# Start-up zero fill of the PSUM area that holds the first adaLN modulation rows

A Trainium2 kernel in raw Bass, reviewed for correctness before it was run.

## The reference

~~~python
import math
import jax, jax.numpy as jnp
from jax import lax
import numpy as np
D_MODEL = 2048
BATCH = 1
SEQ = 256
DEPTH = 2
D_FOURIER = D_MODEL // 2
FOURIER_GROUPS = 8
FOURIER_GROUP_DIM = D_FOURIER // FOURIER_GROUPS
V_HEAD_DIM = 128
D_ATTN = D_MODEL // 2
N_HEADS = D_ATTN // V_HEAD_DIM
QK_NOPE_DIM = 128
QK_ROPE_DIM = 64
QK_HEAD_DIM = QK_NOPE_DIM + QK_ROPE_DIM
Q_LORA_RANK = D_MODEL // 4
KV_LORA_RANK = D_MODEL // 8
D_MIX = D_FOURIER + D_ATTN
IN_SPLITS = (D_FOURIER, D_FOURIER, Q_LORA_RANK, KV_LORA_RANK, QK_ROPE_DIM, D_ATTN)
D_IN = sum(IN_SPLITS)
ROPE_THETA = 10000.0
Q_BLOCK = 128
NORM_EPS = 1e-6
DEEPNORM_ALPHA = (2 * DEPTH) ** 0.25
DEEPNORM_BETA = (8 * DEPTH) ** -0.25
def _layernorm(x, g=None, b=None):
    xf = x.astype(jnp.float32)
    mu = jnp.mean(xf, axis=-1, keepdims=True)
    var = jnp.mean(jnp.square(xf - mu), axis=-1, keepdims=True)
    y = (xf - mu) * lax.rsqrt(var + NORM_EPS)
    if g is not None:
        y = y * g.astype(jnp.float32) + b.astype(jnp.float32)
    return y.astype(x.dtype)
def _rmsnorm(x, g):
    xf = x.astype(jnp.float32)
    y = xf * lax.rsqrt(jnp.mean(jnp.square(xf), axis=-1, keepdims=True) + NORM_EPS)
    return (y * g.astype(jnp.float32)).astype(x.dtype)
def _rope_tables(positions, dtype):
    inv_freq = ROPE_THETA ** (-jnp.arange(0, QK_ROPE_DIM, 2, dtype=jnp.float32) / QK_ROPE_DIM)
    ang = positions.astype(jnp.float32)[..., None] * inv_freq
    return jnp.cos(ang).astype(dtype), jnp.sin(ang).astype(dtype)
def _apply_rope(x, cos, sin):
    x1, x2 = jnp.split(x, 2, axis=-1)
    return jnp.concatenate([x1 * cos - x2 * sin, x2 * cos + x1 * sin], axis=-1)
def _fourier_mix(u, w_fmix):
    B, S, _ = u.shape
    ug = u.reshape(B, S, FOURIER_GROUPS, FOURIER_GROUP_DIM).astype(jnp.float32)
    f = jnp.real(jnp.fft.fftn(ug, axes=(1, 3), norm="ortho")).astype(u.dtype)
    y = jnp.einsum("bsgc,gcd->bsgd", f, w_fmix)
    return y.reshape(B, S, D_FOURIER)
def _mla_attention(q_nope, q_rope, k_nope, k_rope, v):
    B, S, H, _ = q_nope.shape
    nb = S // Q_BLOCK
    scale = 1.0 / math.sqrt(QK_HEAD_DIM)
    qn = q_nope.reshape(B, nb, Q_BLOCK, H, QK_NOPE_DIM).transpose(1, 0, 2, 3, 4)
    qr = q_rope.reshape(B, nb, Q_BLOCK, H, QK_ROPE_DIM).transpose(1, 0, 2, 3, 4)
    def block(args):
        qn_b, qr_b = args
        s = (jnp.einsum("bqhd,bkhd->bhqk", qn_b, k_nope)
             + jnp.einsum("bqhr,bkr->bhqk", qr_b, k_rope)).astype(jnp.float32) * scale
        p = jax.nn.softmax(s, axis=-1).astype(v.dtype)
        return jnp.einsum("bhqk,bkhd->bqhd", p, v)
    o = lax.map(block, (qn, qr))
    return o.transpose(1, 0, 2, 3, 4).reshape(B, S, H * V_HEAD_DIM)
def first_inputs(seed: int = 0) -> dict:
    key = jax.random.key(seed)
    ks = jax.random.split(key, 16)
    f32 = jnp.float32
    x = jax.random.normal(ks[0], (BATCH, SEQ, D_MODEL), f32)
    c = jax.random.normal(ks[1], (BATCH, D_MODEL), f32)
    offs = jax.random.randint(ks[2], (BATCH, 1), 0, SEQ, dtype=jnp.int32)
    positions = (jnp.arange(SEQ, dtype=jnp.int32)[None, :] + offs).astype(jnp.int32)
    w_ada = jax.random.normal(ks[3], (DEPTH, D_MODEL, 3 * D_MODEL), f32) * D_MODEL ** -0.5
    b_ada = 0.02 * jax.random.normal(ks[4], (DEPTH, 3 * D_MODEL), f32)
    w_in = jax.random.normal(ks[5], (DEPTH, D_MODEL, D_IN), f32) * D_MODEL ** -0.5
    q_norm = 1.0 + 0.02 * jax.random.normal(ks[6], (DEPTH, Q_LORA_RANK), f32)
    w_q_b = jax.random.normal(ks[7], (DEPTH, Q_LORA_RANK, N_HEADS * QK_HEAD_DIM), f32) * Q_LORA_RANK ** -0.5
    kv_norm = 1.0 + 0.02 * jax.random.normal(ks[8], (DEPTH, KV_LORA_RANK), f32)
    w_kv_b = jax.random.normal(ks[9], (DEPTH, KV_LORA_RANK, N_HEADS * (QK_NOPE_DIM + V_HEAD_DIM)), f32) * KV_LORA_RANK ** -0.5
    w_fmix = jax.random.normal(ks[10], (DEPTH, FOURIER_GROUPS, FOURIER_GROUP_DIM, FOURIER_GROUP_DIM), f32) * FOURIER_GROUP_DIM ** -0.5
    w_out = jax.random.normal(ks[11], (DEPTH, D_MIX, D_MODEL), f32) * (D_MIX ** -0.5 * DEEPNORM_BETA)
    ln_g = 1.0 + 0.02 * jax.random.normal(ks[12], (DEPTH, D_MODEL), f32)
    ln_b = 0.02 * jax.random.normal(ks[13], (DEPTH, D_MODEL), f32)
    return {"x": x, "c": c, "positions": positions, "w_ada": w_ada, "b_ada": b_ada,
            "w_in": w_in, "q_norm": q_norm, "w_q_b": w_q_b, "kv_norm": kv_norm,
            "w_kv_b": w_kv_b, "w_fmix": w_fmix, "w_out": w_out, "ln_g": ln_g, "ln_b": ln_b}
def first_block(x, c, positions, w_ada, b_ada, w_in, q_norm, w_q_b, kv_norm, w_kv_b,
              w_fmix, w_out, ln_g, ln_b):
    B, S, D = x.shape
    cos, sin = _rope_tables(positions, x.dtype)
    cos_q, sin_q = cos[:, :, None, :], sin[:, :, None, :]
    c_act = jax.nn.silu(c)
    split_pts = list(np.cumsum(IN_SPLITS)[:-1])
    for l in range(DEPTH):
        mod = c_act @ w_ada[l] + b_ada[l]
        shift, scale, gate = jnp.split(mod, 3, axis=-1)
        h = _layernorm(x) * (1.0 + scale[:, None, :]) + shift[:, None, :]
        p = h @ w_in[l]
        u_f, z_f, cq, ckv, k_r, z_a = jnp.split(p, split_pts, axis=-1)
        y_f = _fourier_mix(u_f, w_fmix[l]) * jax.nn.silu(z_f)
        q = (_rmsnorm(cq, q_norm[l]) @ w_q_b[l]).reshape(B, S, N_HEADS, QK_HEAD_DIM)
        q_nope, q_rope = q[..., :QK_NOPE_DIM], _apply_rope(q[..., QK_NOPE_DIM:], cos_q, sin_q)
        kv = (_rmsnorm(ckv, kv_norm[l]) @ w_kv_b[l]).reshape(B, S, N_HEADS, QK_NOPE_DIM + V_HEAD_DIM)
        k_nope, v = kv[..., :QK_NOPE_DIM], kv[..., QK_NOPE_DIM:]
        k_rope = _apply_rope(k_r, cos, sin)
        y_a = _mla_attention(q_nope, q_rope, k_nope, k_rope, v) * jax.nn.silu(z_a)
        y = jnp.concatenate([y_f, y_a], axis=-1) @ w_out[l]
        x = _layernorm(DEEPNORM_ALPHA * x + gate[:, None, :] * y, ln_g[l], ln_b[l])
    return x
DEPTH_2 = 1
N_META = 16
POOL_WIDTH = D_MODEL // 2
POOL_WINDOWS = (2, 4, 8, 16)
N_POOL_GROUPS = len(POOL_WINDOWS)
POOL_GROUP_DIM = POOL_WIDTH // N_POOL_GROUPS
CONV_WIDTH = D_MODEL // 2
CONV_KERNEL = 31
D_FF = 4 * D_MODEL
IN_COLS = POOL_WIDTH + 2 * CONV_WIDTH + 2 * D_MODEL
RMS_EPS = 1e-6
LN_EPS = 1e-5
def rms_norm(x, g):
    xf = x.astype(jnp.float32)
    y = xf * lax.rsqrt(jnp.mean(xf * xf, axis=-1, keepdims=True) + RMS_EPS)
    return (y * g.astype(jnp.float32)).astype(x.dtype)
def layer_norm(x, g, b):
    xf = x.astype(jnp.float32)
    mu = jnp.mean(xf, axis=-1, keepdims=True)
    var = jnp.mean(jnp.square(xf - mu), axis=-1, keepdims=True)
    y = (xf - mu) * lax.rsqrt(var + LN_EPS)
    return (y * g.astype(jnp.float32) + b.astype(jnp.float32)).astype(x.dtype)
def causal_multiscale_pool(z, w_grp, scale):
    B, L, _ = z.shape
    zf = z.astype(jnp.float32).reshape(B, L, N_POOL_GROUPS, POOL_GROUP_DIM)
    cs = jnp.cumsum(zf, axis=1)
    pos = jnp.arange(L)
    means = []
    for g, w in enumerate(POOL_WINDOWS):
        csg = cs[:, :, g]
        lag = jnp.pad(csg[:, : L - w], ((0, 0), (w, 0), (0, 0)))
        cnt = jnp.minimum(pos + 1, w).astype(jnp.float32)[None, :, None]
        means.append((csg - lag) / cnt)
    pooled = jnp.stack(means, axis=2)
    d = (pooled - zf).astype(z.dtype)
    y = jnp.einsum('blgc,gcd->blgd', d, w_grp).reshape(B, L, POOL_WIDTH)
    return y * scale
def conformer_conv(v, gate, w_dw, b_dw, ln_g, ln_b):
    a = v * jax.nn.sigmoid(gate)
    c = lax.conv_general_dilated(
        a, w_dw[:, None, :], window_strides=(1,),
        padding=[(CONV_KERNEL - 1, 0)],
        dimension_numbers=('NWC', 'WIO', 'NWC'),
        feature_group_count=CONV_WIDTH) + b_dw
    return jax.nn.silu(layer_norm(c, ln_g, ln_b))
def second_inputs(seed: int = 0) -> dict:
    key = jax.random.key(seed)
    ks = jax.random.split(key, 24)
    f32 = jnp.float32
    n = lambda k, shape, s: jax.random.normal(k, shape, f32) * s
    gain = lambda k, shape: 1.0 + 0.05 * jax.random.normal(k, shape, f32)
    return {
        "x": jax.random.normal(ks[0], (BATCH, SEQ, D_MODEL), f32),
        "meta": n(ks[1], (N_META, D_MODEL), 1.0),
        "g_pre_mix": gain(ks[2], (DEPTH_2, D_MODEL)),
        "w_in": n(ks[3], (DEPTH_2, D_MODEL, IN_COLS), D_MODEL ** -0.5),
        "w_pool_grp": n(ks[4], (DEPTH_2, N_POOL_GROUPS, POOL_GROUP_DIM, POOL_GROUP_DIM), POOL_GROUP_DIM ** -0.5),
        "pool_scale": gain(ks[5], (DEPTH_2, POOL_WIDTH)),
        "w_pool_out": n(ks[6], (DEPTH_2, POOL_WIDTH, D_MODEL), POOL_WIDTH ** -0.5),
        "w_dw": n(ks[7], (DEPTH_2, CONV_KERNEL, CONV_WIDTH), CONV_KERNEL ** -0.5),
        "b_dw": n(ks[8], (DEPTH_2, CONV_WIDTH), 0.02),
        "conv_ln_g": gain(ks[9], (DEPTH_2, CONV_WIDTH)),
        "conv_ln_b": n(ks[10], (DEPTH_2, CONV_WIDTH), 0.02),
        "w_conv_out": n(ks[11], (DEPTH_2, CONV_WIDTH, D_MODEL), CONV_WIDTH ** -0.5),
        "w_o": n(ks[12], (DEPTH_2, D_MODEL, D_MODEL), D_MODEL ** -0.5),
        "g_post_mix": gain(ks[13], (DEPTH_2, D_MODEL)),
        "g_pre_mlp": gain(ks[14], (DEPTH_2, D_MODEL)),
        "w_up": n(ks[15], (DEPTH_2, D_MODEL, D_FF), D_MODEL ** -0.5),
        "w_down": n(ks[16], (DEPTH_2, D_FF, D_MODEL), D_FF ** -0.5),
        "g_post_mlp": gain(ks[17], (DEPTH_2, D_MODEL)),
    }
def second_block(x, meta, g_pre_mix, w_in, w_pool_grp, pool_scale, w_pool_out,
              w_dw, b_dw, conv_ln_g, conv_ln_b, w_conv_out, w_o, g_post_mix,
              g_pre_mlp, w_up, w_down, g_post_mlp):
    B = x.shape[0]
    meta_b = jnp.broadcast_to(meta[None].astype(x.dtype), (B, N_META, D_MODEL))
    h = jnp.concatenate([meta_b, x], axis=1)
    splits = np.cumsum([POOL_WIDTH, CONV_WIDTH, CONV_WIDTH, D_MODEL]).tolist()
    for l in range(DEPTH_2):
        u = rms_norm(h, g_pre_mix[l])
        proj = u @ w_in[l]
        z_pool, v_conv, g_conv, gate_a, gate_b = jnp.split(proj, splits, axis=-1)
        y_a = causal_multiscale_pool(z_pool, w_pool_grp[l], pool_scale[l]) @ w_pool_out[l]
        y_b = conformer_conv(v_conv, g_conv, w_dw[l], b_dw[l],
                             conv_ln_g[l], conv_ln_b[l]) @ w_conv_out[l]
        m = jax.nn.sigmoid(gate_a) * y_a + jax.nn.sigmoid(gate_b) * y_b
        h = h + rms_norm(m @ w_o[l], g_post_mix[l])
        u = rms_norm(h, g_pre_mlp[l])
        f = jnp.square(jax.nn.relu(u @ w_up[l])) @ w_down[l]
        h = h + rms_norm(f, g_post_mlp[l])
    return h[:, N_META:]
def setup_inputs(seed=0):
    out = dict(first_inputs(seed))
    for name, value in second_inputs(seed + 1).items():
        if name != "x":
            out[name + "_2"] = value
    return out
def reference(
    x, c, positions, w_ada, b_ada, w_in, q_norm, w_q_b, kv_norm, w_kv_b, w_fmix, w_out, ln_g,
    ln_b, meta_2, g_pre_mix_2, w_in_2, w_pool_grp_2, pool_scale_2, w_pool_out_2, w_dw_2, b_dw_2,
    conv_ln_g_2, conv_ln_b_2, w_conv_out_2, w_o_2, g_post_mix_2, g_pre_mlp_2, w_up_2, w_down_2,
    g_post_mlp_2,
):
    x = first_block(
        x, c, positions, w_ada, b_ada, w_in, q_norm, w_q_b, kv_norm, w_kv_b, w_fmix, w_out,
        ln_g, ln_b,
    )
    return second_block(
        x, meta_2, g_pre_mix_2, w_in_2, w_pool_grp_2, pool_scale_2, w_pool_out_2, w_dw_2,
        b_dw_2, conv_ln_g_2, conv_ln_b_2, w_conv_out_2, w_o_2, g_post_mix_2, g_pre_mlp_2,
        w_up_2, w_down_2, g_post_mlp_2,
    )
_drawn_inputs = setup_inputs
def setup_inputs(seed=0):
    import zlib
    import numpy as np
    out = dict(_drawn_inputs(seed))
    spreads = {}
    factors = {'b_ada': 6.314,
     'q_norm': 8.0,
     'w_q_b': 3.469,
     'kv_norm': 8.0,
     'b_dw_2': 3.34,
     'conv_ln_b_2': 6.497}
    for name, (base, spread) in spreads.items():
        noise = np.random.default_rng([zlib.crc32(name.encode()), seed]).standard_normal(out[name].shape)
        drawn = base * np.exp(spread * noise) if base else spread * noise
        out[name] = __import__('jax').numpy.asarray(drawn.astype(out[name].dtype))
    for name, factor in factors.items():
        out[name] = (out[name] * factor).astype(out[name].dtype)
    return out
~~~

## The kernel before

This version read memory that it had not written, or went out of bounds:

~~~text
RuntimeError: Attempt to read data for psum tensor ps (id: 1) accessed memory that's partially uninitialized
~~~

Parts that the change does not touch are left out, as marked.

~~~python
from contextlib import ExitStack, contextmanager
import numpy as np
import concourse.bass as bass
from concourse import mybir
F32 = mybir.dt.float32
F32R = mybir.dt.float32r
I32 = mybir.dt.int32
ALU = mybir.AluOpType
ACT = mybir.ActivationFunctionType
AX = mybir.AxisListType
P = 128
T = 256
META = 16
TM = T + META
D = 2048
KT = D // P
DEPTH = 2
HEADS = 8
GROUPS = 8
ROPE = 64
QT = 512 // P
CT = 256 // P
LAT = QT + CT + 1
CONV = 1024 // P
TAPS = 31
WINDOWS = (2, 4, 8, 16)
FF_BLOCKS = 8192 // D
ALPHA = (2 * DEPTH) ** 0.25
SM_SCALE = 1.0 / float(np.sqrt(192.0))
CH = 16 * P
HALF = CH // 2
RAW = 3
FIRST = 8
L_FMIX = FIRST
L_DFT = FIRST + 1
L_FOUR = FIRST + 1
L_HEAD = L_FOUR + 2 * GROUPS
L_OUT = L_HEAD + 2 * HEADS
PER_LAYER = L_OUT + KT
B2_MIX = DEPTH * PER_LAYER
MIX = 5
# ... lines 42 to 45 left out
CHUNKS = B2_FF + 2 * KT * FF_BLOCKS
ADA = 3 * DEPTH * KT
ADA0 = 2 * KT
VECTORS = (("c", KT), ("b_ada", 2 * DEPTH * KT), ("q_norm", DEPTH * QT), ("kv_norm", DEPTH * CT),
# ... lines 50 to 52 left out
COL = {}
NV = 0
# ... lines 55 to 57 left out
NC_ = 2 * P + 3
BLK = 512
CW_BANKS = (0, 2, 3, 1)
R_GATE, R_LNG, R_LNB, R_MIX, R_MLP = 0, DEPTH, 2 * DEPTH, 3 * DEPTH, 3 * DEPTH + 1
# ... lines 62 to 80 left out
def build(nc, stream, ada0, ada, vectors, rows, taps, consts, positions, x, meta, out):
    with ExitStack() as ctx:
        def sb(name, cols, dt=F32):
            return ctx.enter_context(nc.sbuf_tensor(name, [P, cols], dt))
        def sem(name):
            return ctx.enter_context(nc.semaphore(name))
# ... lines 87 to 90 left out
        X = sb("X", 2 * D)
# ... lines 92 to 116 left out
        ps = ctx.enter_context(nc.psum_tensor("ps", [P, 8 * 512], F32))
        def bank(b, a=0, n=T):
            return ps[:, b * 512 + a:b * 512 + a + n]
        def two_tiles(t, i):
            return t[:, i * 2 * TM:(i + 1) * 2 * TM].rearrange("p (k t) -> p k t", k=2)[:, :, META:TM]
# ... lines 122 to 189 left out
        small = sem("small")
        ones_set, c_tanh, c_ready = sem("ones_set"), sem("c_tanh"), sem("c_ready")
        quarter_set = sem("quarter_set")
        rope_arg, rope_sin = sem("rope_arg"), sem("rope_sin")
# ... lines 194 to 229 left out
        SMALL = 3 * 16
        NORM = {n: i for i, n in enumerate(("meta", "lat0", "lat1", "conv"))}
        TOK = {n: i for i, n in enumerate(("pre0", "post0", "post0b", "pre1", "pre1b", "post1", "post1b", "mix", "mixb",
# ... lines 233 to 312 left out
        def _(pe):
# ... lines 314 to 431 left out
            def ada_chunk(c):
# ... lines 433 to 436 left out
                for k in range(4):
                    at = KT + 4 * s + k
                    o = pe.matmul(ps[32 * k:32 * k + 1, 2 * 512:3 * 512], csil[:, at:at + 1],
                                  ada0_slot(c % 3)[:, k * 512:(k + 1) * 512], start=s == 0, stop=s == 3)
                o.then_inc(ada0_used, 1)
            def turn_row(r):
# ... lines 443 to 450 left out
                o.then_inc(col_ps, 1)
            pe.wait_ge(ones_set, 1)
            pe.wait_ge(c_ready, 1)
            for c in range(ADA0):
# ... lines 455 to 472 left out
            for l in range(DEPTH):
                G = l * PER_LAYER
# ... lines 475 to 733 left out
        def _(ac):
# ... lines 735 to 791 left out
            for l in range(DEPTH):
                G = l * PER_LAYER
# ... lines 794 to 959 left out
                if i >= 2:
                    ac.wait_ge(cm_sum, i - 1)
                ac.activation(sc[:, (i % 2) * 2 * T:(i % 2 + 1) * 2 * T], conv_out[:, 2 * i * T:(2 * i + 2) * T],
                              ACT.Square).then_inc(cm_sq, 1)
            def gate_b(i, b, first=False):
                g, g0 = B2_GATE + 4 * i + b, B2_GATE + b
                ac.wait_ge(weights_used, g + 1)
                if not first:
                    ac.wait_ge(gt_done, 2 * i)
                ac.activation(sc[:, b * T:(b + 1) * T], bank(3 + b), ACT.Tanh, scale=0.5).then_inc(gt_tanh, 1)
                after(g, g0)
            def branches(i, b):
                g, g0 = B2_GATE + 4 * i + 2 + b, B2_GATE + b
                ac.wait_ge(weights_used, g + 1)
                after(g, g0)
            ac.wait_ge(cm_fold, 1)
            gate_b(0, 0, True)
            rstd("conv")
            for k in range(CONV + 2):
                if k < CONV:
                    ac.wait_ge(cn_y, k + 1)
                    ac.activation(cn_buf(k), conv_out[:, k * T:(k + 1) * T], ACT.Tanh, scale=0.5).then_inc(cn_tanh, 1)
                if k >= 2:
                    ac.wait_ge(cn_mul, k - 1)
                    ac.activation(y_hi[:, (k - 2) * T:(k - 1) * T], conv_out[:, (k - 2) * T:(k - 1) * T],
                                  ACT.Copy, scale=0.5).then_inc(cn_h, 1)
                if k == 3:
                    gate_b(0, 1, True)
            branches(0, 0)
            branches(0, 1)
            with ac.Fori(1, KT // 2 - 1) as i:
                for b in range(2):
                    gate_b(i, b)
                for b in range(2):
                    branches(i, b)
            last = KT // 2 - 1
            for b in range(2):
                gate_b(last, b)
            for i in range(KT // 2):
                if i == 3:
                    branches(last, 0)
                if i == last:
                    branches(last, 1)
                ac.wait_ge(gt_done, 2 * i + 2)
                to = a_hi[:, i * 2 * TM:(i + 1) * 2 * TM].rearrange("p (k t) -> p k t", k=2)[:, :, META:TM]
                ac.activation(to, wide[:, i * 2 * T:(i + 1) * 2 * T].rearrange("p (k t) -> p k t", k=2),
                              ACT.Copy, scale=0.5).then_inc(mm_h, 1)
            def wo_square(j, t):
                if t:
                    ac.wait_ge(weights_used, B2_WO + 4 * j + 4)
                else:
                    ac.wait_ge(first_tok, TOK0["wo"] + j + 1)
                if j:
                    ac.wait_ge(wo_sq, 2 * j + t - 1)
                ac.activation(sc[:, t * BLK:(t + 1) * BLK], bank(wo_bank(j, t), 0, BLK), ACT.Square,
                              accum_out=sums(t, j, 1)).then_inc(wo_sq, 1)
            ac.activation(stat[:, 0:1], ones[:, 0:1], ACT.Sqrt)
            for c in range(15):
                after(B2_WO + c, B2_WO + c)
                if c % 4 == 3:
                    wo_square(c // 4, 0)
                    wo_square(c // 4, 1)
            wo_square(3, 0)
            root("wo", 0, 1e-6, scale=1.0 / D)
            wo_square(3, 1)
            root("wob", 1, 1e-6, scale=1.0 / D)
            after(B2_WO + 15, B2_WO + 15)
            for q in range(4):
                scaled(3, q, "g_pre_mlp")
            def up(f, i, b, first):
                m = 16 * f + 2 * i + b
                g = B2_FF + 32 * f + 2 * i + b
                ac.wait_ge(weights_used, g + 1)
                if not first:
                    ac.wait_ge(f_lo, m - 1)
                ac.activation(sc[:, b * T:(b + 1) * T], bank(b), ACT.Relu).then_inc(f_relu, 1)
                ac.wait_ge(f_relu, m + 1)
                ac.activation(y_hi[:, bass.ds((2 * i + b) * T, T)], sc[:, b * T:(b + 1) * T], ACT.Square)\
                    .then_inc(f_hi, 1)
                after(g, B2_FF + b)
            def down(f, last=False):
                for c in range(14 if last else 16):
                    g = B2_FF + KT + 32 * f + c
                    ac.wait_ge(weights_used, g + 1)
                    after(g, B2_FF + c)
                    if last and c % 4 == 3:
                        square_f(c // 4, 0)
                        square_f(c // 4, 1)
            def square_f(j, t):
                ac.wait_ge(f_acc, 8 * (FF_BLOCKS - 1) + 2 * j + t + 1)
                if j:
                    ac.wait_ge(f_osq, 2 * j + t - 1)
                ac.activation(sc[:, t * BLK:(t + 1) * BLK], wide[:, t * D + j * BLK:t * D + (j + 1) * BLK], ACT.Square,
                              accum_out=sums(t, j, 1)).then_inc(f_osq, 1)
            for b in range(2):
                up(0, 0, b, True)
                ac.activation(wide[:, b * D:(b + 1) * D], X[:, b * D:(b + 1) * D], ACT.Square,
                              accum_out=var(b)).then_inc(h_sq, 1)
            with ac.Fori(1, KT // 2) as i:
                for b in range(2):
                    up(0, i, b, False)
            down(0)
            with ac.Fori(1, FF_BLOCKS - 1) as f:
                with ac.Fori(0, KT // 2) as i:
                    for b in range(2):
                        up(f, i, b, False)
                down(f)
            f = FF_BLOCKS - 1
            with ac.Fori(0, KT // 2) as i:
                for b in range(2):
                    up(f, i, b, False)
            down(f, True)
            square_f(3, 0)
            root("out", 0, floor_(0), scale=1.0 / D)
            square_f(3, 1)
            root("outb", 1, floor_(1), scale=1.0 / D)
        @block.vector
        def _(ve):
            own = Chain(ve, dve)
            def split(g, slot, dft=False, halves=range(2)):
                n = HALF // 2 if dft else HALF
                for h in halves:
                    ve.wait_ge(hi_ready, 2 * g + h + 1)
                    if dft:
                        to, hi = dft_lo[:, h * n:(h + 1) * n], dft_hi[:, h * n:(h + 1) * n]
                    else:
                        s = slice(slot * CH + h * n, slot * CH + (h + 1) * n)
                        to, hi = w_lo[:, s], w_hi[:, s]
                    ve.tensor_tensor(to, raw[:, bass.ds((g % RAW) * CH + h * n, n)], hi.bitcast(F32),
                                     ALU.subtract).then_inc(lo_ready, 1)
            def after(g, base):
                split(g + 2, slot_of(base + 2))
            def sub_hi(out_, exact, hi):
                return ve.tensor_tensor(out_, exact, hi.bitcast(F32), ALU.subtract)
            def over_tokens(t, k):
                return t.unsqueeze(1).to_broadcast([P, k, T])
            def tiles(t, k):
                return t.rearrange("p (k t) -> p k t", k=k)
            def add_ada(a, par):
                ve.wait_ge(ada_landed[par], 8 * (a - par) + (16 - 8 * ADA0))
                if not (isinstance(a, int) and a == ADA0):
                    ve.wait_ge(ada_step, a - ADA0)
                ve.scalar_tensor_tensor(out=ada_acc, in0=ada_ring[:, par * CH:(par + 1) * CH],
                                        scalar=csil[:, bass.ds(KT + a % KT, 1)], in1=ada_acc,
                                        op0=ALU.mult, op1=ALU.add).then_inc(ada_step, 1)
            def clear_ada(r):
                if r > 2:
                    ve.wait_ge(ada_summed, r - 2)
                ve.memset(ada_acc, 0.0).then_inc(ada_clear, 1)
                ve.wait_ge(ada_clear, r - 1)
            def read_mod(r):
                ve.wait_ge(ada_summed, r - 1)
                at = (r - r // 3) * KT
                ve.scalar_tensor_tensor(out=mod[:, at:at + KT], in0=bank(7, 0, KT),
                                        scalar=1.0 if r % 3 == 1 else 0.0, in1=v("b_ada", at, KT),
                                        op0=ALU.add, op1=ALU.add).then_inc(mod_ready, 1)
                clear_ada(r + 1)
            def read_gate(l):
                r = 3 * l + 2
                ve.wait_ge(grow_in, 16 * (l + 1))
                ve.wait_ge(ada_summed, r - 1)
                for b in range(4):
                    s = slice(b * BLK, (b + 1) * BLK)
                    o = ve.tensor_tensor(grow[:, s], grow[:, s], bank(4 + b, 0, BLK), ALU.add)
                o.then_inc(mod_ready, 1)
                if r + 1 < 3 * DEPTH:
                    clear_ada(r + 1)
            def rstd(name, part, total_, count, eps):
                ve.tensor_scalar(part, total_, 1.0 / count, eps, ALU.mult, ALU.add).then_inc(ln_var, 1)
                ve.wait_ge(ln_std, NORM[name] + 1)
                own.link(ve.reciprocal(part, part))
            def aggregate(name, t):
                ve.bn_aggr(ln[:, 48 + 2 * t:50 + 2 * t], parts(t)).then_inc(tok_var, 1)
                ve.wait_ge(tok_var, TOK[name] + 1)
            def total(name, t):
                ve.tensor_reduce(var(t), sums(t), AX.X, ALU.add).then_inc(tok_var, 1)
            def invert(name, t, n=1):
                ve.wait_ge(tok_std, TOK[name] + 1)
                own.link(ve.reciprocal(ln[:, 52 + t:52 + t + n], ln[:, 52 + t:52 + t + n]))
            def stage(n, q):
                for t in range(2):
                    to = staged_buf(q)[:, t * BLK:(t + 1) * BLK]
                    if n < 2:
                        o = ve.tensor_scalar(to, xt(t, q), mean(t), rstd_(t), ALU.subtract, ALU.mult)
                    else:
                        o = ve.tensor_scalar(to, xt(t, q), rstd_(t), None, ALU.mult)
                    o.then_inc(staged, 1)
            def split_modulated(n, i):
                pair = staged_buf(i // 2)[:, (i % 2) * 2 * T:(i % 2 + 1) * 2 * T]
                ve.wait_ge(fm_y, KT * n + 2 * i + 2)
                ve.tensor_copy(two_tiles(a_hi, i), tiles(pair, 2)).then_inc(fm_hi, 1)
                ve.wait_ge(fm_hi, 8 * n + i + 1)
                sub_hi(two_tiles(a_lo, i), tiles(pair, 2), two_tiles(a_hi, i)).then_inc(ln_lo, 1)
            def split_scaled(n, i, gain):
                ve.wait_ge(fm_hi, 16 + KT * (n - 2) + 2 * i + 2)
                for m in (2 * i, 2 * i + 1):
                    o = ve.scalar_tensor_tensor(out=a_tile(a_lo, m), in0=turned_tile(n, m), scalar=v(gain, m),
                                                in1=a_tile(a_hi, m).bitcast(F32), op0=ALU.mult, op1=ALU.subtract)
                o.then_inc(ln_lo, 1)
            ve.memset(ones[:, :], 1.0)
            ve.memset(ps[:, 6 * 512:8 * 512], 0.0).then_inc(ones_set, 1)
            ve.wait_ge(c_tanh, 1)
            own.link(ve.scalar_tensor_tensor(out=csil[:, KT:2 * KT], in0=csil[:, 0:KT], scalar=1.0,
                                             in1=v("c", 0, KT), op0=ALU.add, op1=ALU.mult))
            ve.tensor_scalar(csil[:, KT:2 * KT], csil[:, KT:2 * KT], 0.5, None, ALU.mult).then_inc(c_ready, 1)
            ve.wait_ge(c_ready, 1)
            own.link(ve.memset(quarter, 0.0))
            for k in range(4):
                o = ve.memset(csil[32 * k:32 * k + 1, 8:9], 1.0)
            o.then_inc(quarter_set, 1)
            def add_square(i, acc, squares_sem, acc_sem):
                ve.wait_ge(squares_sem, i + 1)
                sq = sc[:, (i % 2) * 2 * T:(i % 2 + 1) * 2 * T]
                if i:
                    ve.wait_ge(acc_sem, i)
                    ve.tensor_tensor(acc, acc, sq, ALU.add).then_inc(acc_sem, 1)
                else:
                    ve.tensor_copy(acc, sq).then_inc(acc_sem, 1)
            ve.wait_ge(x_in, 16)
            for t in range(2):
                for j in range(4):
                    o = ve.bn_stats(parts(t)[:, 6 * j:6 * j + 6], xt(t, j))
            own.link(o)
            own.link(ve.bn_aggr(ln[:, 48:50], parts(0)))
            ve.bn_aggr(ln[:, 50:52], parts(1)).then_inc(tok_var, 1)
            ve.wait_ge(small, SMALL)
            own.link(ve.tensor_tensor(sc[:, 2 * T:2 * T + KT * META], mt, mt, ALU.mult))
            ve.tensor_reduce(zs[:, 0:META], sc[:, 2 * T:2 * T + KT * META].rearrange("p (k t) -> p t k", k=KT),
                             AX.X, ALU.add).then_inc(m_sq, 1)
            ve.wait_ge(m_acc, 1)
            rstd("meta", meta_rs, bank(5, 0, META), D, 1e-6)
            own.link(ve.tensor_tensor(mt.rearrange("p (k t) -> p k t", k=KT),
                                      mt.rearrange("p (k t) -> p k t", k=KT),
                                      meta_rs.unsqueeze(1).to_broadcast([P, KT, META]), ALU.mult))
            ve.tensor_tensor(mt.rearrange("p (k t) -> p k t", k=KT),
                             mt.rearrange("p (k t) -> p k t", k=KT),
                             v("g_pre_mix", 0, KT).unsqueeze(2).to_broadcast([P, KT, META]), ALU.mult)\
                .then_inc(am_y, 1)
            two_pi = 2.0 * np.pi
            c1 = float(np.float32(6.28125))
            c2 = float(np.round((two_pi - c1) * 2.0 ** 17) / 2.0 ** 17)
            c3 = float(np.float32(two_pi - c1 - c2))
            freq, phase, sign = (con[:, 2 * P + i:2 * P + i + 1] for i in range(3))
            magic = 1.5 * 2.0 ** 23
            ang, turns_ = zs, sc[:, 0:T]
            own.link(ve.tensor_copy(ang[:, :], pos))
            own.link(ve.tensor_scalar(ang[:, :], ang[:, :], freq, None, ALU.mult))
            own.link(ve.tensor_scalar(sc[:, T:2 * T], ang[:, :], phase, 1.0 / two_pi, ALU.add, ALU.mult))
            own.link(ve.tensor_scalar(turns_, sc[:, T:2 * T], magic, None, ALU.add))
            own.link(ve.tensor_scalar(turns_, turns_, magic, None, ALU.subtract))
            for c in (c1, c2, c3):
                own.link(ve.scalar_tensor_tensor(out=ang[:, :], in0=turns_, scalar=-c, in1=ang[:, :],
                                                 op0=ALU.mult, op1=ALU.add))
            own.link(ve.tensor_scalar(ang[:, :], ang[:, :], phase, None, ALU.add))
            ve.tensor_scalar(ang[:, :], ang[:, :], float(np.float32(3.1415925)), float(np.float32(-3.1415925)),
                             ALU.min, ALU.max).then_inc(rope_arg, 1)
            ve.wait_ge(rope_sin, 1)
            own.link(ve.tensor_scalar(rope[:, :], rope[:, :], sign, None, ALU.mult))
            ve.wait_ge(am_h, 1)
            lo3, hi3 = (t[:, :].rearrange("p (k t) -> p k t", k=KT)[:, :, 0:META] for t in (a_lo, a_hi))
            sub_hi(lo3, mt.rearrange("p (k t) -> p k t", k=KT), hi3).then_inc(am_l, 1)
            def read_mod0(q):
                ve.wait_ge(col_ps, 2 * q + 2)
                for third in range(2):
                    ve_mod = mod[:, KT * third + 4 * q:KT * third + 4 * q + 4]
                    o = ve.scalar_tensor_tensor(out=ve_mod, in0=bank(3, 4 * third, 4),
                                                scalar=float(third), in1=v("b_ada", KT * third + 4 * q, 4),
                                                op0=ALU.add, op1=ALU.add)
                o.then_inc(col_in, 1)
            ve.wait_ge(tok_var, TOK["pre0"] + 1)
            invert("pre0", 0, 2)
            stage(0, 0)
            stage(0, 1)
            for q in range(4):
                split(2 * q, 0)
                read_mod0(q)
                split_modulated(0, 2 * q)
                split_modulated(0, 2 * q + 1)
                split(2 * q + 1, 1)
                if q < 2:
                    stage(0, q + 2)
            clear_ada(2)
            for l in range(DEPTH):
                G = l * PER_LAYER
                A = (2 + 3 * l) * KT
                split(G + L_FMIX, 0)
                ve.wait_ge(u_h, 8 * l + 1)
                sub_hi(u_lo, lat_ps(LAT), u_hi).then_inc(u_l, 1)
                ve.tensor_tensor(sc[:, 3 * T:4 * T], lat_ps(LAT - 1), rope[:, :], ALU.mult).then_inc(kr_rot, 1)
                def lat_add(m):
                    ve.wait_ge(lat_sq, 6 * l + m + 1)
                    acc = sc[:, 0:T] if m < QT else sc[:, T:2 * T]
                    if m:
                        ve.wait_ge(lat_acc, 6 * l + m)
                    if m in (0, QT):
                        ve.tensor_copy(acc, sc[:, 2 * T:3 * T]).then_inc(lat_acc, 1)
                    else:
                        ve.tensor_tensor(acc, acc, sc[:, 2 * T:3 * T], ALU.add).then_inc(lat_acc, 1)
                def cw(j):
                    b, trig, g4 = CW_BANKS[j], j // 2, j % 2
                    to, hi = (t[:, g4 * 4 * T:(g4 + 1) * 4 * T].rearrange("p (g c) -> p g c", g=4)
                              [:, :, trig * P:(trig + 1) * P] for t in (cw_lo, cw_hi))
                    ve.wait_ge(cw_h, 4 * l + j + 1)
                    sub_hi(to, bank(b, 0, 512).rearrange("p (g c) -> p g c", g=4), hi).then_inc(cw_l, 1)
                lat_add(0)
                lat_add(1)
                cw(0)
                cw(1)
                split(G + L_DFT, None, True)
                split(G + L_DFT + 1, 1)
                cw(2)
                cw(3)
                for m in range(2, QT + CT):
                    lat_add(m)
                split(G + L_DFT + 2, 0)
                ve.wait_ge(lat_stat, l + 1)
                rs_parts = [(rs[:, 0:T], bank(1), QT * P), (rs[:, T:2 * T], bank(1, T), CT * P)]
                for (part, whole, count), o in zip(rs_parts, (own.link, lambda ins: ins.then_inc(ln_var, 1))):
                    o(ve.tensor_scalar(part, whole, 1.0 / count, 1e-6, ALU.mult, ALU.add))
                def latents(tiles_):
                    if tiles_[0] == 0:
                        ve.wait_ge(ln_std, NORM[f"lat{l}"] + 1)
                        own.link(ve.reciprocal(rs[:, :], rs[:, :]))
                    for m in (*tiles_, None):
                        if m is not None:
                            gain = v("q_norm", l * QT + m) if m < QT else v("kv_norm", l * CT + m - QT)
                            row_ = rs[:, 0:T] if m < QT else rs[:, T:2 * T]
                            if m >= 2:
                                ve.wait_ge(lat_l, 6 * l + m - 1)
                            ve.scalar_tensor_tensor(out=sc[:, (m % 2) * T:(m % 2 + 1) * T], in0=lat_ps(m),
                                                    scalar=gain, in1=row_, op0=ALU.mult, op1=ALU.mult)\
                                .then_inc(lat_y, 1)
                        if m != tiles_[0]:
                            n = tiles_[-1] if m is None else m - 1
                            ve.wait_ge(lat_h, 6 * l + n + 1)
                            s = slice(n * T, (n + 1) * T)
                            sub_hi(lat_lo[:, s], sc[:, (n % 2) * T:(n % 2 + 1) * T], lat_hi[:, s])\
                                .then_inc(lat_l, 1)
                def y_tile(t, o):
                    ve.scalar_tensor_tensor(out=sc[:, 2 * T:3 * T], in0=o, scalar=0.5, in1=zs[:, :],
                                            op0=ALU.mult, op1=ALU.mult).then_inc(y_mul, 1)
                def y_rest(t):
                    ve.wait_ge(y_h, 16 * l + t + 1)
                    sub_hi(y_lo[:, bass.ds(t * T, T)], sc[:, 2 * T:3 * T], y_hi[:, bass.ds(t * T, T)])\
                        .then_inc(y_l, 1)
                def gate(t, b):
                    ve.wait_ge(z_tanh, 16 * l + t + 1)
                    ve.scalar_tensor_tensor(out=zs[:, :], in0=th[:, 0:T], scalar=1.0, in1=bank(b),
                                            op0=ALU.add, op1=ALU.mult).then_inc(z_ready, 1)
                def after_ada(g, base, a, par, with_ada):
                    if with_ada:
                        add_ada(a, par)
                    after(g, base)
                def group(q, first, adds=2, late=False):
                    a0 = A + 3 if not late else A + 2
                    a = 2 * q + a0
                    g, g0 = G + L_FOUR + 2 * q, G + L_FOUR + 2
                    if not first:
                        ve.wait_ge(u_h, 8 * l + q + 1)
                        sub_hi(u_lo, bank(0), u_hi).then_inc(u_l, 1)
                        after_ada(g, g0, a, a0 % 2, adds > 0)
                        ve.wait_ge(yf_ps, 8 * l + q)
                        ve.wait_ge(z_ready, 16 * l + q)
                        y_tile(q - 1, bank(2))
                        y_rest(q - 1)
                    gate(q, 2 if first else 1)
                    if first:
                        add_ada(a, a0 % 2)
                    after_ada(g + 1, g0 + 1, a + 1, (a0 + 1) % 2, adds > 1)
                    ve.wait_ge(t_h, 8 * l + q + 1)
                    sub_hi(t_lo, bank(3, 0, 2 * T), t_hi).then_inc(t_l, 1)
                for a in range(3):
                    add_ada(A + a, a % 2)
                group(0, True)
                with ve.Fori(1, GROUPS // 2) as q:
                    group(q, False)
                group(GROUPS // 2, False)
                latents(range(3))
                group(GROUPS // 2 + 1, False)
                latents(range(3, QT + CT))
                group(GROUPS // 2 + 2, False, 1)
                read_gate(l)
                group(GROUPS - 1, False, 2 if l == 0 else 0, late=True)
                ve.wait_ge(kr_h, l + 1)
                sub_hi(kr_lo, bank(4), kr_hi).then_inc(kr_l, 1)
                ve.wait_ge(yf_ps, 8 * (l + 1))
                ve.wait_ge(z_ready, 16 * l + GROUPS)
                y_tile(GROUPS - 1, bank(2))
                y_rest(GROUPS - 1)
                def turned(h):
                    ve.wait_ge(pt_h, 8 * l + h + 1)
                    sub_hi(pt_lo, bank(3, 0, 2 * T), pt_hi).then_inc(pt_l, 1)
                def head(h, first, with_ada):
                    a = 2 * h + (A + KT + 2)
                    g, g0 = G + L_HEAD + 2 * h, G + L_HEAD
                    ve.wait_ge(q_h, 3 * (8 * l + h) + 1)
                    ve.tensor_tensor(sc[:, 3 * T:4 * T], bank(0, T), rope[:, :], ALU.mult).then_inc(qr_rot, 1)
                    sub_hi(qn_lo, bank(0), qn_hi).then_inc(q_l, 1)
                    ve.wait_ge(q_h, 3 * (8 * l + h) + 2)
                    sub_hi(kn_lo, bank(1), kn_hi).then_inc(q_l, 1)
                    ve.wait_ge(q_h, 3 * (8 * l + h) + 3)
# ... lines 1361 to 1761 left out
def kernel(**i):
# ... lines 1763 to 1792 left out
    for name, a in arrays.items():
        arrays[name] = a = np.ascontiguousarray(a)
        aps[name] = nc.dram_tensor(f"in_{name}", a.shape, mybir.dt.from_np(a.dtype), kind="ExternalInput").ap()
    out = nc.dram_tensor("out", (T, D), F32, kind="ExternalOutput").ap()
# ... lines 1797 to 1801 left out
~~~

## The change

The first layer's shift and scale rows come from one-column matmuls. Their partial sums sit on partitions 0, 32, 64 and 96 of PSUM bank 2, and a later matmul with a four-ones `quarter` column folds and turns them. The step that takes the rows out of PSUM covers all 128 partitions, so the untouched ones must hold written, finite values, such as zeros. The change points the start-up Vector memset at the whole of bank 2, where the rows are now summed, in place of banks 6 and 7.

~~~diff
--- before.py
+++ after.py
@@ -1156,9 +1156,9 @@
                     o = ve.scalar_tensor_tensor(out=a_tile(a_lo, m), in0=turned_tile(n, m), scalar=v(gain, m),
                                                 in1=a_tile(a_hi, m).bitcast(F32), op0=ALU.mult, op1=ALU.subtract)
                 o.then_inc(ln_lo, 1)
             ve.memset(ones[:, :], 1.0)
-            ve.memset(ps[:, 6 * 512:8 * 512], 0.0).then_inc(ones_set, 1)
+            ve.memset(bank(2, 0, 512), 0.0).then_inc(ones_set, 1)
             ve.wait_ge(c_tanh, 1)
             own.link(ve.scalar_tensor_tensor(out=csil[:, KT:2 * KT], in0=csil[:, 0:KT], scalar=1.0,
                                              in1=v("c", 0, KT), op0=ALU.add, op1=ALU.mult))
             ve.tensor_scalar(csil[:, KT:2 * KT], csil[:, KT:2 * KT], 0.5, None, ALU.mult).then_inc(c_ready, 1)
~~~

## The check

The check is the build for the chip, then a run in the instruction-level simulator with its race detector on. The run must end, and the outputs must be finite and agree with the reference within bounds. The ways it can end:

A. it passes
B. a data race: two accesses to the same memory (SBUF, PSUM or DRAM) that nothing orders, a PSUM bank conflict among them
C. a semaphore race: a wait that different increments can meet, or an increment or clear that is not ordered with a wait and can change what the wait sees
D. deadlock or hang: instructions wait on each other for ever, whether the build finds the cycle, the simulator stops, or the run times out
E. NaN or inf turns up in an output or on the way
F. wrong values: finite, but they differ from the reference by more than the check allows
G. a read of memory that was never written or still holds another tile's data, or an access out of bounds
H. the build refuses the kernel: no space, an operand or instruction that the hardware rules do not allow, or a check of the builder such as low-precision accumulation
I. the chip stops the program with an error

## The review, before the run

**The failing read.** `ada_chunk` writes `ps[32 * k:32 * k + 1, 2 * 512:3 * 512]`, so four partitions of bank 2 hold data and 124 do not. The old memset covered `6 * 512:8 * 512`. A 128-partition read of bank 2 would then be "partially uninitialized", which is exactly the message. `bank(2, 0, 512)` expands to `ps[:, 1024:1536]`: all partitions, all 512 columns, fp32. The write covers what such a read can touch and keeps the four-byte rule for Vector writes to PSUM.

**Ordering of the fill.** The memset carries `.then_inc(ones_set, 1)`, and PE executes `pe.wait_ge(ones_set, 1)` before its loop over `ADA0`. The memset of `ones` comes earlier on the same engine. The reader of the rows comes after PE, so it is ordered behind the fill. No visible Vector instruction in the prologue reads bank 2, so the reader is probably ScalarE.

**Written bits.** The Trainium skill's PSUM page says a `first_mm` matmul clears bits, not data, over the bank and the quadrants it writes. `start=s == 0` is issued once per `k`, each in its own quadrant, so the four open groups do not disturb each other. The zeros on the other partitions survive all eight rows, since matmuls with M=1 leave them alone. The fold is therefore 0·0 there, not NaN·0.

**What lost its fill.** Banks 6 and 7 are no longer zeroed.
- `read_mod` reads `bank(7, 0, KT)`, presumably 16 full-height column sums.
- `read_gate` reads `bank(4 + b, 0, BLK)`, presumably full-height broadcast sums.
- The latent tiles appear to fill banks 4 to 7: eight tiles of 256 columns, with `lat_ps(LAT - 1)` the rope tile and `lat_ps(LAT)` the first Fourier group. The rope tile is multiplied by `rope[:, :]` over 128 partitions, so it needs 128 weight columns. One chunk of 2048 columns is four k-tiles of 4·128, which fits.
- Zeros in only two of those four banks could not have been the accumulation seed for all latents. The old fill looks like a leftover of an earlier row placement.

**Bank 3.** `read_mod0(q)` waits for `col_ps` at 2q+2, so both thirds are present, and reads columns 0 to 7. Four passes need 8 increments, which 32 chunks at four per row supply. `col_in` rises once per pass. The bias offsets `KT * third + 4 * q` and the added `float(third)` match shift and 1+scale.

**Reuse of banks 2 and 3.** `CW_BANKS` uses both later. The last latent chunks need `ln_lo`, which Vector raises only after `read_mod0(3)`, so bank 3 has been read by then. The last row must have left bank 2 before its turn could raise `col_ps`.

**Other prologue items.** The quarter column is zeroed after `c_ready`, and its ones follow through `own.link`. If `quarter` is `csil[:, 8:9]`, it overwrites only the used tanh half. `add_ada` at a=32 and a=33 waits for 16 in each parity. `clear_ada(2)` follows the last `read_mod0`, and its wait is for 1.

**Least trusted.** The left-out start of `ada_chunk`, the body of `turn_row` and the PE loop over `ADA0` deserve the least trust. With one bank for all rows, chunk 4r must wait until row r−1 has been copied out. PE must also issue the meta sum (`m_acc`) before it blocks on `col_in`, because Vector waits for `m_acc` before `read_mod0(0)`. The previous run may have stopped at the first row, so the later rows and the interleaved latent chunks may never have been exercised. Nothing shown contradicts them, and the bank map (0 and 1 for transposes, 2 rows, 3 columns, 4 to 7 latents) is coherent, though the transpose banks are inferred.

Chances: A 0.60, B 0.10, C 0.03, D 0.10, E 0.01, F 0.07, G 0.07, H 0.01, I 0.01.

Forecast: A.

## The result

The version failed with a data race.

~~~text
RaceCondition: Single-core race (core 0)
WRITE(grow) without proper synchronization with prior op READ(grow) which is DVE instruction #50, but this WRITE is only synchronized with DVE instructions through #49.
Prior Instruction I-11163 : DVE TensorTensor wait:S[fm_hi]>=2 out=[dt.float32r@a_lo_set+560:[[4352, 128], [272, 2], [1, 256]]] in=[dt.float32@grow_set+512:[[2048, 128], [1, 512]], dt.float32@a_hi_set+560:[[4352, 128], [272, 2], [1, 256]]] op=AluOpType.subtract  update:S[ln_lo]++1
Current Instruction I-11169 : DVE TensorScalarPtr out=[dt.float32@grow_set+512:[[2048, 128], [1, 512]]] in=[dt.float32@X_set+3072:[[4096, 128], [1, 512]], dt.float32@ln_set+50:[[64, 128], [1, 1]], dt.float32@ln_set+53:[[64, 128], [1, 1]]] op0=AluOpType.subtract reverse0=False op1=AluOpType.mult reverse1=False apply_transpose=False is_tensor_scalar_addr=False is_scalar_tensor_tensor=False is_tensor_tensor_scan=False negate_second_output=False  update:S[staged]++1
~~~

## The repair

A later version passed the same check. Against the failing version:

~~~diff
--- before.py
+++ after.py
@@ -1231,18 +1231,19 @@
             stage(0, 0)
             stage(0, 1)
             for q in range(4):
                 split(2 * q, 0)
                 read_mod0(q)
                 split_modulated(0, 2 * q)
                 split_modulated(0, 2 * q + 1)
                 split(2 * q + 1, 1)
                 if q < 2:
+                    ve.wait_ge(ln_lo, 2 * q + 2)
                     stage(0, q + 2)
             clear_ada(2)
             for l in range(DEPTH):
                 G = l * PER_LAYER
                 A = (2 + 3 * l) * KT
                 split(G + L_FMIX, 0)
                 ve.wait_ge(u_h, 8 * l + 1)
                 sub_hi(u_lo, lat_ps(LAT), u_hi).then_inc(u_l, 1)
                 ve.tensor_tensor(sc[:, 3 * T:4 * T], lat_ps(LAT - 1), rope[:, :], ALU.mult).then_inc(kr_rot, 1)
~~~

## Why

**The fault.** It lies in Vector code that the change does not touch. In the start-up loop, `split_modulated(0, 2 * q + 1)` reads a staged buffer. Three lines later `stage(0, q + 2)` fills that storage again, and nothing on Vector waits for the read to finish.

**The read named by the tool.**
- It writes `a_lo_set+560`. `two_tiles(a_lo, i)` starts at i·2·272 + 16, which is 560 for i = 1.
- It waits for `fm_hi` >= 2. The code waits for `8 * n + i + 1`, so n = 0 and i = 1.
- It is therefore the `sub_hi` in `split_modulated(0, 1)`, trip q = 0. Its first input, `pair`, is `grow` from column 512, 512 columns long.

**The write named by the tool.**
- It reads `X_set+3072` (t·2048 + q·512 for t = 1, quarter 2), `ln_set+50` and `ln_set+53`. This is the t = 1 half of `stage(0, 2)`, also in trip q = 0.
- Its output is `grow_set+512`, 512 columns. `staged_buf(2)` thus covers the same columns as `staged_buf(0)`.

**Why "through #49".** Counting Vector compute instructions from 1 through the printed prologue:
- the two `stage` calls before the loop take 39 to 42;
- `split(0, 0)` takes 43 and 44, and `read_mod0(0)` takes 45 and 46;
- `split_modulated(0, 0)` takes 47 and 48;
- the `tensor_copy` of `split_modulated(0, 1)` is 49 and its `sub_hi` is 50.

The `fm_hi` wait ahead of 50 proves that 49 has finished. After 50 come two subtracts of `split(1, 1)` (51, 52), which wait only on `hi_ready`, and then `stage(0, 2)` (53, 54). No wait proves that 50 has finished. Instruction 53 passes because the reads of its half of `grow` (47, 48) are covered by 49. Instruction 54 overwrites what 50 reads, and the checker objects.

**Relation to the change.** The earlier run stopped on a partly unwritten read of `ps`. The memset of bank 2 removed that stop, and the run then went on to this older hazard. The later version keeps `ve.memset(bank(2, 0, 512), 0.0)` and passes, so that line has no part in the race.

**The repair.** The single added line is `ve.wait_ge(ln_lo, 2 * q + 2)` before `stage(0, q + 2)`. Each `split_modulated` raises `ln_lo` once, on its last instruction, which is the last reader of its pair. The only other raiser shown is `split_scaled`, with n of 2 or more in its counts. At q = 0 the value 2 needs the subtracts for i = 0 and 1. At q = 1 the value 4 needs those for i = 2 and 3.

The wait is met by increments that stand earlier in the same queue, so it adds no circular wait. It really orders the overwrite after the read; it is more than a way to quiet the checker. The version with it passes.

**Not settled.** The formula of `staged_buf` and the reader of bank 2 are left out. The tool stopped at q = 0. That `stage(0, 3)` at q = 1 had the same hazard follows from the pattern of the code, but it is not run on its own.

## On a chip

Harm on a chip looks unlikely, though nothing shown settles it: this is a write after a read on one in-order engine, with three Vector instructions between reader and writer. The Trainium skill's VectorE page measures stale data only for a read after a write with no semaphore between consecutive operations, and reports that one intervening Vector operation removes it; it gives no measurement for a write that follows a read in an earlier instruction.

## The review in hindsight

The review traced the memset and its bank well, and the passing version keeps that line. It missed the fault because it never followed the staged buffers.

It noted that "The previous run may have stopped at the first row", but applied this only to PE's rows and the interleaved latent chunks. It then concluded "Nothing shown contradicts them". By the same reasoning the Vector loop from `read_mod0(0)` on may never have been exercised either, and that loop is printed in full.

"Other prologue items" covers the quarter column, `add_ada` and `clear_ada(2)`. It passes over `stage(0, q + 2)`, which stands after `split_modulated(0, 2 * q + 1)`.

The address of `staged_buf` is left out, but the code suggests its depth. Two stages run before the loop, and each of the first two trips stages quarter q + 2 only after quarter q has been split. That is the pattern of a two-buffer ring, so the refill needs proof that the last read is over.

The code also shows that order on Vector itself is made explicit: `own.link`, and `ve.wait_ge(fm_hi, 8 * n + i + 1)` between a copy and the subtract behind it. The subtract raises `ln_lo`, yet no printed Vector line in that loop waits for it. The review mentioned `ln_lo` only for bank 3. Letter B got 0.10, with no doubt named on Vector.

## What to carry to other kernels

When a change removes the error that stopped a run, review the code after that stop as if it were new, because the stopped run did not check it. For each buffer filled again inside a loop, find its last reader on each engine that reads it and the wait that proves this reader has finished, even when reader and writer share an engine. In this checker's account a wait on the Vector instruction just before the last reader covers the Vector instructions up to that one and leaves the reader itself open, as "through #49" against #50 shows.
